# A change to a kernel

A Trainium2 kernel in Tile. Each change is traced through the code before it is run; then its result is given, and at the end why.

## The inputs

From the reference program:

~~~python
D_MODEL = 1024
BATCH = 1
SEQ = 1024
DEPTH = 1
CHUNK = 64
CONV_WIDTH = D_MODEL
CONV_GROUPS = 16
CONV_K = 3
LRU_WIDTH = D_MODEL
LRU_HEADS = 16
LRU_HEAD_DIM = LRU_WIDTH // LRU_HEADS
LRU_CONV_K = 4
LRU_C = 8.0
D_FF = ((-(-8 * D_MODEL // 3)) + 255) // 256 * 256
RMS_EPS = 1e-6
IN_WIDTHS = (CONV_WIDTH, CONV_WIDTH, CONV_WIDTH, LRU_WIDTH, LRU_WIDTH, D_MODEL, D_MODEL)
IN_TOTAL = sum(IN_WIDTHS)
SPLIT_POINTS = tuple(int(v) for v in np.cumsum(IN_WIDTHS)[:-1])
kernel_name = "hybrid_shortconv_rglru_gated_merge"
_drawn_inputs = setup_inputs
def setup_inputs(seed: int = 0) -> dict:
    key = jax.random.key(seed)
    ks = jax.random.split(key, 24)
    f32 = jnp.float32
    nrm = lambda k, shape, fan_in: jax.random.normal(k, shape, f32) * (fan_in ** -0.5)
    x = jax.random.normal(ks[0], (BATCH, SEQ, D_MODEL), f32)
    ln1_g = 1.0 + 0.02 * jax.random.normal(ks[1], (DEPTH, D_MODEL), f32)
    w_in = nrm(ks[2], (DEPTH, D_MODEL, IN_TOTAL), D_MODEL)
    conv_a_w = nrm(ks[3], (DEPTH, CONV_K, CONV_WIDTH), CONV_K)
    conv_b_w = nrm(ks[4], (DEPTH, LRU_CONV_K, LRU_WIDTH), LRU_CONV_K)
    conv_b_b = 0.02 * jax.random.normal(ks[5], (DEPTH, LRU_WIDTH), f32)
    lru_wa = nrm(ks[6], (DEPTH, LRU_HEADS, LRU_HEAD_DIM, LRU_HEAD_DIM), LRU_HEAD_DIM)
    lru_ba = 0.02 * jax.random.normal(ks[7], (DEPTH, LRU_WIDTH), f32)
    lru_wx = nrm(ks[8], (DEPTH, LRU_HEADS, LRU_HEAD_DIM, LRU_HEAD_DIM), LRU_HEAD_DIM)
    lru_bx = 0.02 * jax.random.normal(ks[9], (DEPTH, LRU_WIDTH), f32)
    u = jax.random.uniform(ks[10], (DEPTH, LRU_WIDTH), f32, 0.9, 0.999)
    s = u ** (1.0 / LRU_C)
    lru_lambda = jnp.log(s) - jnp.log1p(-s)
    w_out_a = nrm(ks[11], (DEPTH, CONV_WIDTH, D_MODEL), CONV_WIDTH)
    w_out_b = nrm(ks[12], (DEPTH, LRU_WIDTH, D_MODEL), LRU_WIDTH)
    gate_bias = 0.02 * jax.random.normal(ks[13], (DEPTH, 2, D_MODEL), f32)
    w_o = nrm(ks[14], (DEPTH, D_MODEL, D_MODEL), D_MODEL)
    ln2_g = 1.0 + 0.02 * jax.random.normal(ks[15], (DEPTH, D_MODEL), f32)
    w_ffn_gate = nrm(ks[16], (DEPTH, D_MODEL, D_FF), D_MODEL)
    w_ffn_up = nrm(ks[17], (DEPTH, D_MODEL, D_FF), D_MODEL)
    w_ffn_down = nrm(ks[18], (DEPTH, D_FF, D_MODEL), D_FF)
    final_g = 1.0 + 0.02 * jax.random.normal(ks[19], (D_MODEL,), f32)
    return {"x": x, "ln1_g": ln1_g, "w_in": w_in, "conv_a_w": conv_a_w,
            "conv_b_w": conv_b_w, "conv_b_b": conv_b_b, "lru_wa": lru_wa,
            "lru_ba": lru_ba, "lru_wx": lru_wx, "lru_bx": lru_bx,
            "lru_lambda": lru_lambda, "w_out_a": w_out_a, "w_out_b": w_out_b,
            "gate_bias": gate_bias, "w_o": w_o, "ln2_g": ln2_g,
            "w_ffn_gate": w_ffn_gate, "w_ffn_up": w_ffn_up,
            "w_ffn_down": w_ffn_down, "final_g": final_g}
def setup_inputs(seed=0):
    import zlib
    import numpy as np
    out = dict(_drawn_inputs(seed))
    spreads = {}
    factors = {'ln1_g': 2.743,
     'lru_ba': 59.662,
     'lru_bx': 54.703,
     'gate_bias': 8.0,
     'ln2_g': 12.072,
     'final_g': 8.047,
     'conv_b_b': 4.791}
    for name, (base, spread) in spreads.items():
        noise = np.random.default_rng([zlib.crc32(name.encode()), seed]).standard_normal(out[name].shape)
        drawn = base * np.exp(spread * noise) if base else spread * noise
        out[name] = __import__('jax').numpy.asarray(drawn.astype(out[name].dtype))
    for name, factor in factors.items():
        out[name] = (out[name] * factor).astype(out[name].dtype)
    return out
~~~

## The kernel

This version passes the check below.

~~~python
from contextlib import ExitStack
import concourse.bass as bass
import concourse.tile as tile
from concourse import mybir
from concourse._compat import with_exitstack
F32 = mybir.dt.float32
F32R = mybir.dt.float32r
AF = mybir.ActivationFunctionType
ALU = mybir.AluOpType
P = 128
T = 1024
D = 1024
KT = D // P
HN = 512
NFF = 22
EPS = 1e-6
GROUPS = (5, 5, 5, 4, 3)
V_CA, V_CB, V_CBB, V_BA, V_BX, V_LAM = 0, 24, 56, 64, 72, 80
V_GA, V_GB, V_G1, V_G2, V_GF = 88, 96, 104, 112, 120
NV = 128
C_B, C_C, C_X, C_XB, C_G, C_GA, C_GB = 0, 8, 16, 24, 32, 40, 48
@with_exitstack
def trunk(ctx: ExitStack, tc: tile.TileContext, xT, w_in, w_oa, w_ob, w_o, w_g, w_u, w_d, lru, vec, out):
    nc = tc.nc
    cp = ctx.enter_context(tc.tile_pool(name="cp", bufs=1))
    pa = ctx.enter_context(tc.tile_pool(name="pa", bufs=32))
    pt = ctx.enter_context(tc.tile_pool(name="pt", bufs=11))
    pw = ctx.enter_context(tc.tile_pool(name="pw", bufs=2))
    dr = ctx.enter_context(tc.tile_pool(name="dr", bufs=1, space=bass.MemoryType.DRAM))
    pp = ctx.enter_context(tc.tile_pool(name="pp", bufs=4, space=bass.MemoryType.PSUM))
    cnt = [0]
    def nm(s):
        cnt[0] += 1
        return f"{s}{cnt[0]}"
    def at(s):
        return pa.tile([P, T], F32R, tag="a", name=nm(s))
    def tt(s, dt=F32):
        return pt.tile([P, T], dt, tag="t", name=nm(s))
    def ps():
        return pp.tile([P, T], F32, tag="ps", name=nm("ps"))
    sc = cp.tile([P, NV], F32, name="sc")
    nc.gpsimd.dma_start(sc, vec)
    ones = cp.tile([P, P], F32R, name="ones")
    nc.vector.memset(ones.bitcast(F32), 1.0)
    epst = cp.tile([P, 1], F32, name="epst")
    nc.vector.memset(epst, EPS)
    def col(base, c):
        return sc[:, base + c : base + c + 1]
    def split(src, hi, lo):
        nc.scalar.activation(hi, src, AF.Copy)
        nc.vector.tensor_sub(lo, src, hi.bitcast(F32))
    def load_w(ap, n, dma=None):
        raw = pw.tile([P, n], F32, tag="raw", name=nm("raw"), bufs=3)
        hi = pw.tile([P, n], F32R, tag="whi", name=nm("whi"))
        lo = pw.tile([P, n], F32R, tag="wlo", name=nm("wlo"))
        nc.sync.dma_start(raw, ap)
        split(raw, hi, lo)
        return hi, lo
    def mm_k(pst, w, act, k, kw, start, stop, halves=(0, 1)):
        whi, wlo = w
        ahi, alo = act
        ws = slice(kw * P, (kw + 1) * P)
        for n, (l, r) in enumerate(((wlo, ahi), (whi, alo), (whi, ahi))):
            for h in halves:
                hs = slice(h * HN, (h + 1) * HN)
                nc.tensor.matmul(
                    pst[:, hs], lhsT=l[:, ws], rhs=r[:, hs],
                    start=start and n == 0, stop=stop and n == 2,
                )
    def mm(pst, w, acts):
        n = len(acts)
        for k in range(n):
            mm_k(pst, w, acts[k], k, k, k == 0, k == n - 1)
    def win(c):
        return w_in[c].rearrange("p k m -> p (k m)")
    lam = sc[:, V_LAM : V_LAM + 8]
    sp = cp.tile([P, 8], F32, name="sp")
    e1 = cp.tile([P, 8], F32, name="e1")
    e2 = cp.tile([P, 8], F32, name="e2")
    e3 = cp.tile([P, 8], F32, name="e3")
    cpos = cp.tile([P, 8], F32, name="cpos")
    cneg = cp.tile([P, 8], F32, name="cneg")
    nc.scalar.activation(e1, lam, AF.Abs)
    nc.scalar.activation(e1, e1, AF.Exp, scale=-1.0)
    nc.vector.tensor_scalar(e2, e1, 2.0, None, op0=ALU.add)
    nc.vector.reciprocal(e2, e2)
    nc.vector.tensor_mul(e1, e1, e2)
    nc.vector.tensor_mul(e2, e1, e1)
    nc.vector.tensor_scalar(e3, e2, 2.0 / 17, 2.0 / 15, op0=ALU.mult, op1=ALU.add)
    for d in (13, 11, 9, 7, 5, 3, 1):
        nc.vector.tensor_mul(e3, e3, e2)
        nc.vector.tensor_scalar(e3, e3, 2.0 / d, None, op0=ALU.add)
    nc.vector.tensor_mul(e3, e3, e1)
    nc.vector.tensor_scalar(sp, lam, -1.0, 0.0, op0=ALU.mult, op1=ALU.max)
    nc.vector.tensor_add(sp, sp, e3)
    nc.vector.tensor_scalar(cpos, sp, 8.0, None, op0=ALU.mult)
    nc.vector.tensor_scalar(cneg, sp, -8.0, None, op0=ALU.mult)
    def sum_sq(srcs_done, src, S):
        if srcs_done == 0:
            nc.scalar.activation(S, src, AF.Square)
        else:
            q = tt("sq")
            nc.scalar.activation(q, src, AF.Square)
            nc.gpsimd.tensor_add(S, S, q)
    def rstd(S, R):
        shi, slo = tt("shi", F32R), tt("slo", F32R)
        split(S, shi, slo)
        pst = ps()
        for n, s in enumerate((slo, shi)):
            for h in range(2):
                hs = slice(h * HN, (h + 1) * HN)
                nc.tensor.matmul(pst[:, hs], lhsT=ones, rhs=s[:, hs], start=n == 0, stop=n == 1)
        v, y = tt("v"), tt("y")
        nc.vector.tensor_scalar(v, pst, 1.0 / D, EPS, op0=ALU.mult, op1=ALU.add)
        nc.scalar.activation(y, v, AF.Sqrt)
        nc.vector.reciprocal(R, y)
        nc.vector.tensor_mul(v, v, R)
        nc.vector.scalar_tensor_tensor(v, v, -0.5, R, op0=ALU.mult, op1=ALU.mult)
        nc.vector.scalar_tensor_tensor(R, v, 1.5, R, op0=ALU.add, op1=ALU.mult)
    R = cp.tile([P, T], F32, name="R")
    order = [C_XB + 0, C_XB + 1, C_G + 0]
    S = tt("S")
    h1 = []
    first_w = []
    raws = []
    for c in range(KT):
        xt = tt("x")
        nc.sync.dma_start(xt, xT[c * P : (c + 1) * P, :])
        hi, lo = at("h"), at("h")
        nc.scalar.activation(hi, xt, AF.Copy, scale=col(V_G1, c))
        nc.vector.scalar_tensor_tensor(lo, xt, col(V_G1, c), hi.bitcast(F32), op0=ALU.mult, op1=ALU.subtract)
        h1.append((hi, lo))
        sum_sq(c, xt, S)
        if c < 3:
            raws.append(win(order[c]))
            if c < 2:
                first_w.append(load_w(raws[c], D))
    def conv_taps(u, src, base, nk):
        for k in range(nk - 1):
            sh = nk - 1 - k
            nc.vector.scalar_tensor_tensor(
                u[:, sh:], src[:, : T - sh], base(k), u[:, sh:], op0=ALU.mult, op1=ALU.add
            )
    yB = [None] * KT
    us = [None] * KT
    gel = [None] * KT
    def ev_xb(c):
        def f(p):
            xb, u = tt("xb"), tt("u")
            nc.vector.tensor_mul(xb, p, R)
            nc.scalar.activation(u, xb, AF.Identity, scale=col(V_CB + 24, c), bias=col(V_CBB, c))
            conv_taps(u, xb, lambda k: col(V_CB + 8 * k, c), 4)
            uh, ul = tt("uh", F32R), tt("ul", F32R)
            split(u, uh, ul)
            us[c] = (u, uh, ul)
        return f
    def ev_g(c):
        def f(p):
            g = tt("g")
            nc.vector.tensor_mul(g, p, R)
            nc.scalar.activation(g, g, AF.Gelu_apprx_tanh)
            gel[c] = g
            lru_tail(c)
        return f
    hs_ = [None] * KT
    def lru_core(c, pr, pi):
        u, uh, ul = us[c]
        r, i, a, w = tt("r"), tt("i"), tt("aa"), tt("w")
        nc.scalar.activation(r, pr, AF.Sigmoid, bias=col(V_BA, c))
        nc.scalar.activation(i, pi, AF.Sigmoid, bias=col(V_BX, c))
        nc.gpsimd.tensor_mul(i, i, u)
        nc.scalar.activation(a, r, AF.Exp, scale=cneg[:, c : c + 1])
        nc.scalar.activation(r, r, AF.Tanh, scale=cpos[:, c : c + 1])
        nc.scalar.activation(w, a, AF.Square)
        nc.vector.scalar_tensor_tensor(w, w, 1.0, r, op0=ALU.add, op1=ALU.mult)
        nc.scalar.activation(w, w, AF.Sqrt)
        nc.vector.tensor_mul(w, w, i)
        nc.vector.tensor_tensor_scan(r, a, w, 0.0, op0=ALU.mult, op1=ALU.add)
        hs_[c] = r
    def lru_tail(c):
        if hs_[c] is None or gel[c] is None:
            return
        g = gel[c]
        nc.vector.tensor_mul(g, hs_[c], g)
        hi, lo = at("yb"), at("yb")
        split(g, hi, lo)
        yB[c] = (hi, lo)
    def gates(c, w):
        _, uh, ul = us[c]
        pr, pi = ps(), ps()
        for g, pst in ((0, pr), (1, pi)):
            mm_k(pst, w, (uh, ul), 0, g, True, True)
        lru_core(c, pr, pi)
        lru_tail(c)
    items = []
    def proj(c, ev):
        def f(w):
            p = ps()
            mm(p, w, h1)
            ev(p)
        items.append((win(c), D, f))
    def gate_item(c):
        items.append((lru[c].rearrange("p g m -> p (g m)"), 2 * P, lambda w, c=c: gates(c, w)))
    def first(ws):
        pss = [ps() for _ in range(3)]
        for k in range(KT):
            for p, w in zip(pss, ws):
                mm_k(p, w, h1[k], k, k, k == 0, k == KT - 1)
        rstd(S, R)
        ev_xb(0)(pss[0])
        ev_xb(1)(pss[1])
        ev_g(0)(pss[2])
    first_w.append(load_w(raws[2], D))
    gate_item(0)
    for c in range(2, KT):
        proj(C_XB + c, ev_xb(c))
        proj(C_G + c - 1, ev_g(c - 1))
        gate_item(c - 1)
    proj(C_G + KT - 1, ev_g(KT - 1))
    gate_item(KT - 1)
    dsa = [dr.tile([P, T], F32, name=f"dsa{c}") for c in range(KT)]
    dmb = [dr.tile([P, T], F32, name=f"dmb{c}") for c in range(KT)]
    sgB = [None] * KT
    def ev_gate(m, base, keep):
        def f(p):
            g = tt("sg")
            nc.vector.tensor_mul(g, p, R)
            nc.scalar.activation(g, g, AF.Sigmoid, bias=col(base, m))
            if keep:
                sgB[m] = g
            else:
                nc.gpsimd.dma_start(dsa[m], g)
        return f
    def outb(m):
        def f(w):
            p = ps()
            mm(p, w, yB)
            g = sgB[m]
            nc.vector.tensor_mul(g, g, p)
            nc.gpsimd.dma_start(dmb[m], g)
        items.append((w_ob[m].rearrange("p k m -> p (k m)"), D, f))
    for m in range(KT):
        proj(C_GB + m, ev_gate(m, V_GB, True))
        proj(C_GA + m, ev_gate(m, V_GA, False))
        outb(m)
    yA = [None] * KT
    cxs = [None] * KT
    rr = [None]
    def ev_c(c):
        def f(p):
            if rr[0] is None:
                rr[0] = tt("rr")
                nc.vector.tensor_mul(rr[0], R, R)
            t = tt("c")
            nc.vector.tensor_mul(t, p, rr[0])
            cxs[c] = t
        return f
    def ev_x(c):
        def f(p):
            t = cxs[c]
            nc.vector.tensor_mul(t, t, p)
            cv = tt("cv")
            nc.scalar.activation(cv, t, AF.Copy, scale=col(V_CA + 16, c))
            conv_taps(cv, t, lambda k: col(V_CA + 8 * k, c), 3)
            cxs[c] = cv
        return f
    def ev_b(c):
        def f(p):
            b = tt("b")
            nc.vector.tensor_mul(b, p, R)
            nc.vector.tensor_mul(b, b, cxs[c])
            hi, lo = at("ya"), at("ya")
            split(b, hi, lo)
            yA[c] = (hi, lo)
        return f
    for c in range(KT):
        proj(C_C + c, ev_c(c))
        proj(C_X + c, ev_x(c))
        proj(C_B + c, ev_b(c))
    mg = [None] * KT
    def outa(m):
        def f(w):
            s, b = tt("s"), tt("mb")
            nc.gpsimd.dma_start(s, dsa[m])
            nc.gpsimd.dma_start(b, dmb[m])
            p = ps()
            mm(p, w, yA)
            nc.vector.tensor_mul(s, s, p)
            nc.vector.tensor_add(s, s, b)
            hi, lo = at("mg"), at("mg")
            split(s, hi, lo)
            mg[m] = (hi, lo)
        items.append((w_oa[m].rearrange("p k m -> p (k m)"), D, f))
    for m in range(KT):
        outa(m)
    x2 = [None] * KT
    h2 = [None] * KT
    s2 = [None]
    def wo(m):
        def f(w):
            x = tt("x2")
            nc.gpsimd.dma_start(x, xT[m * P : (m + 1) * P, :])
            p = ps()
            mm(p, w, mg)
            nc.vector.tensor_add(x, x, p)
            x2[m] = x
            hi, lo = at("h2"), at("h2")
            nc.scalar.activation(hi, x, AF.Copy, scale=col(V_G2, m))
            nc.vector.scalar_tensor_tensor(lo, x, col(V_G2, m), hi.bitcast(F32), op0=ALU.mult, op1=ALU.subtract)
            h2[m] = (hi, lo)
            if m == 0:
                s2[0] = tt("S2")
            sum_sq(m, x, s2[0])
        items.append((w_o[m].rearrange("p k m -> p (k m)"), D, f))
    for m in range(KT):
        wo(m)
    mids = [None] * NFF
    gs = [None]
    def ff_g(j):
        def f(w):
            p = ps()
            mm(p, w, h2)
            if j == 0:
                rstd(s2[0], R)
            g = tt("fg")
            nc.vector.tensor_mul(g, p, R)
            nc.scalar.activation(g, g, AF.Silu)
            gs[0] = g
        items.append((w_g[j].rearrange("p k m -> p (k m)"), D, f))
    def ff_u(j):
        def f(w):
            p = ps()
            mm(p, w, h2)
            g = gs[0]
            u = tt("fu")
            nc.vector.tensor_mul(u, p, R)
            nc.vector.tensor_mul(u, u, g)
            hi, lo = at("m"), at("m")
            split(u, hi, lo)
            mids[j] = (hi, lo)
        items.append((w_u[j].rearrange("p k m -> p (k m)"), D, f))
    def down(j0, n):
        for m in range(KT):
            def f(w, m=m):
                p = ps()
                mm(p, w, mids[j0 : j0 + n])
                nc.vector.tensor_add(x2[m], x2[m], p)
            items.append((w_d[m][:, j0 : j0 + n, :].rearrange("p k m -> p (k m)"), n * P, f))
    S3 = [None]
    def down_last(j0, n):
        for m in range(KT):
            def f(w, m=m):
                p = ps()
                mm(p, w, mids[j0 : j0 + n])
                nc.vector.tensor_add(x2[m], x2[m], p)
                if m == 0:
                    S3[0] = tt("S3")
                sum_sq(m, x2[m], S3[0])
            items.append((w_d[m][:, j0 : j0 + n, :].rearrange("p k m -> p (k m)"), n * P, f))
    ends = []
    j0 = 0
    for n in GROUPS:
        ends.append((j0, n))
        j0 += n
    gi = 0
    for j in range(NFF):
        ff_g(j)
        ff_u(j)
        if gi < len(ends) - 1:
            b, n = ends[gi]
            if (gi < len(ends) - 2 and j == b + n) or j == NFF - 1:
                down(b, n)
                gi += 1
    down_last(*ends[-1])
    AHEAD = 2
    loaded = {}
    def ensure(i):
        if i < len(items) and i not in loaded:
            loaded[i] = load_w(items[i][0], items[i][1])
    first(first_w)
    ensure(0)
    for i in range(len(items)):
        for d in range(AHEAD):
            ensure(i + d)
        items[i][2](loaded.pop(i))
    rstd(S3[0], R)
    for m in range(KT):
        nc.vector.scalar_tensor_tensor(x2[m], x2[m], col(V_GF, m), R, op0=ALU.mult, op1=ALU.mult)
        nc.sync.dma_start(out[m * P : (m + 1) * P, :], x2[m])
def kernel(x, ln1_g, w_in, conv_a_w, conv_b_w, conv_b_b, lru_wa, lru_ba, lru_wx, lru_bx, lru_lambda,
           w_out_a, w_out_b, gate_bias, w_o, ln2_g, w_ffn_gate, w_ffn_up, w_ffn_down, final_g):
    import numpy as np
    import concourse.bacc as bacc
    from concourse.bass_utils import run_bass_kernel_spmd
    def cols(a):
        a = np.asarray(a)
        return a.reshape(-1, KT, P).transpose(2, 0, 1).reshape(P, -1)
    def chunks(w):
        w = np.asarray(w)
        k, n = w.shape
        return np.ascontiguousarray(w.reshape(k // P, P, n // P, P).transpose(2, 1, 0, 3))
    vec = np.concatenate(
        [cols(a) for a in (conv_a_w[0], conv_b_w[0], conv_b_b[0], lru_ba[0], lru_bx[0], lru_lambda[0],
                           gate_bias[0], ln1_g[0], ln2_g[0], final_g)], axis=1)
    wa, wx = np.asarray(lru_wa)[0], np.asarray(lru_wx)[0]
    lru = np.zeros((KT, P, 2, P), wa.dtype)
    for c in range(KT):
        for g, w in enumerate((wa, wx)):
            lru[c, :64, g, :64] = w[2 * c]
            lru[c, 64:, g, 64:] = w[2 * c + 1]
    arrays = {
        "xT": np.ascontiguousarray(np.asarray(x)[0].T),
        "w_in": chunks(w_in[0]),
        "w_oa": chunks(w_out_a[0]),
        "w_ob": chunks(w_out_b[0]),
        "w_o": chunks(w_o[0]),
        "w_g": chunks(w_ffn_gate[0]),
        "w_u": chunks(w_ffn_up[0]),
        "w_d": chunks(w_ffn_down[0]),
        "lru": lru,
        "vec": np.ascontiguousarray(vec),
    }
    nc = bacc.Bacc("TRN2", target_bir_lowering=False, num_devices=1)
    args = [nc.dram_tensor(f"in_{n}", a.shape, mybir.dt.from_np(a.dtype), kind="ExternalInput").ap()
            for n, a in arrays.items()]
    o = nc.dram_tensor("out_0", (D, T), F32, kind="ExternalOutput").ap()
    with tile.TileContext(nc) as tc:
        trunk(tc, *args, o)
    r = run_bass_kernel_spmd(nc, [{f"in_{n}": a for n, a in arrays.items()}], core_ids=[0])
    return np.ascontiguousarray(r.results[0]["out_0"].T)[None]
~~~

## The check

Each version is built for the chip and then run in the instruction-level simulator with its race detector on. The run must end, and the outputs must be finite and agree with the reference within bounds. A version can fail by a data race, a semaphore race, a deadlock, NaN or inf, wrong values, a read of memory that it has not written, or a refusal by the build. The simulator fills memory that was never written with NaN and refuses most reads of bytes that still belong to an earlier tile. Tile gives a tile its slot at its first write; tiles of one tag take their slots in the order in which the code first writes them, while other ready work may be reordered; a deadlock over slots is found when the kernel is built.

## Change 1, to the kernel above

~~~diff
--- before.py
+++ after.py
@@ -15,12 +15,13 @@
 NFF = 22
 EPS = 1e-6
 GROUPS = (5, 5, 5, 4, 3)
+PIECES = ((0, 512), (512, 256), (768, 256))
 V_CA, V_CB, V_CBB, V_BA, V_BX, V_LAM = 0, 24, 56, 64, 72, 80
 V_GA, V_GB, V_G1, V_G2, V_GF = 88, 96, 104, 112, 120
 NV = 128
 C_B, C_C, C_X, C_XB, C_G, C_GA, C_GB = 0, 8, 16, 24, 32, 40, 48
 @with_exitstack
-def trunk(ctx: ExitStack, tc: tile.TileContext, xT, w_in, w_oa, w_ob, w_o, w_g, w_u, w_d, lru, vec, out):
+def trunk(ctx: ExitStack, tc: tile.TileContext, xT, w_in, w_first, w_oa, w_ob, w_o, w_g, w_u, w_d, lru, vec, out):
     nc = tc.nc
     cp = ctx.enter_context(tc.tile_pool(name="cp", bufs=1))
     pa = ctx.enter_context(tc.tile_pool(name="pa", bufs=32))
@@ -40,8 +41,8 @@
         return pp.tile([P, T], F32, tag="ps", name=nm("ps"))
     sc = cp.tile([P, NV], F32, name="sc")
     nc.gpsimd.dma_start(sc, vec)
-    ones = cp.tile([P, P], F32R, name="ones")
-    nc.vector.memset(ones.bitcast(F32), 1.0)
+    ones = cp.tile([P, P], F32, name="ones")
+    nc.vector.memset(ones, 1.0)
     epst = cp.tile([P, 1], F32, name="epst")
     nc.vector.memset(epst, EPS)
     def col(base, c):
@@ -73,6 +74,52 @@
             mm_k(pst, w, acts[k], k, k, k == 0, k == n - 1)
     def win(c):
         return w_in[c].rearrange("p k m -> p (k m)")
+    def sum_sq(first, src, S, add):
+        if first:
+            nc.scalar.activation(S, src, AF.Square)
+        else:
+            q = tt("sq")
+            nc.scalar.activation(q, src, AF.Square)
+            add(S, S, q)
+    def sum_all(parts, pst, n=T):
+        for i, s in enumerate(parts):
+            for h in range(0, n, HN):
+                hs = slice(h, min(h + HN, n))
+                nc.tensor.matmul(pst[:, hs], lhsT=ones, rhs=s[:, hs], start=i == 0, stop=i == len(parts) - 1)
+    def rstd(pst, R, n=T):
+        v, y = tt("v")[:, :n], tt("y")[:, :n]
+        nc.scalar.activation(y, pst[:, :n], AF.Ln, scale=1.0 / D, bias=epst[:, 0:1])
+        nc.scalar.activation(y, y, AF.Exp, scale=-0.5)
+        nc.vector.tensor_scalar(v, pst[:, :n], 1.0 / D, EPS, op0=ALU.mult, op1=ALU.add)
+        nc.vector.tensor_mul(v, v, y)
+        nc.vector.scalar_tensor_tensor(v, v, -0.5, y, op0=ALU.mult, op1=ALU.mult)
+        nc.vector.scalar_tensor_tensor(R, v, 1.5, y, op0=ALU.add, op1=ALU.mult)
+    R = cp.tile([P, T], F32, name="R")
+    FIRST = (C_XB + 0, C_G + 0, C_GA + 0)
+    S = tt("S")
+    h1 = []
+    first_ps = [ps() for _ in FIRST]
+    first_s = ps()
+    def load_first(k):
+        w = load_w(w_first[k], len(FIRST) * P)
+        xt = tt("x")
+        nc.sync.dma_start(xt, xT[k * P : (k + 1) * P, :])
+        return w, xt
+    pend = [load_first(0), load_first(1)]
+    for k in range(KT):
+        if k + 2 < KT:
+            pend.append(load_first(k + 2))
+        w, xt = pend.pop(0)
+        hi, lo = at("h"), at("h")
+        nc.scalar.activation(hi, xt, AF.Copy, scale=col(V_G1, k))
+        nc.vector.scalar_tensor_tensor(lo, xt, col(V_G1, k), hi.bitcast(F32), op0=ALU.mult, op1=ALU.subtract)
+        h1.append((hi, lo))
+        sum_sq(k == 0, xt, S, nc.vector.tensor_add)
+        if k == KT - 1:
+            sum_all((S,), first_s)
+            rstd(first_s, R)
+        for n, p in enumerate(first_ps):
+            mm_k(p, w, h1[k], k, n, k == 0, k == KT - 1)
     lam = sc[:, V_LAM : V_LAM + 8]
     sp = cp.tile([P, 8], F32, name="sp")
     e1 = cp.tile([P, 8], F32, name="e1")
@@ -82,59 +129,19 @@
     cneg = cp.tile([P, 8], F32, name="cneg")
     nc.scalar.activation(e1, lam, AF.Abs)
     nc.scalar.activation(e1, e1, AF.Exp, scale=-1.0)
-    nc.vector.tensor_scalar(e2, e1, 2.0, None, op0=ALU.add)
+    nc.gpsimd.tensor_scalar(e2, e1, 2.0, None, op0=ALU.add)
     nc.vector.reciprocal(e2, e2)
-    nc.vector.tensor_mul(e1, e1, e2)
-    nc.vector.tensor_mul(e2, e1, e1)
-    nc.vector.tensor_scalar(e3, e2, 2.0 / 17, 2.0 / 15, op0=ALU.mult, op1=ALU.add)
+    nc.gpsimd.tensor_mul(e1, e1, e2)
+    nc.gpsimd.tensor_mul(e2, e1, e1)
+    nc.gpsimd.tensor_scalar(e3, e2, 2.0 / 17, 2.0 / 15, op0=ALU.mult, op1=ALU.add)
     for d in (13, 11, 9, 7, 5, 3, 1):
-        nc.vector.tensor_mul(e3, e3, e2)
-        nc.vector.tensor_scalar(e3, e3, 2.0 / d, None, op0=ALU.add)
-    nc.vector.tensor_mul(e3, e3, e1)
-    nc.vector.tensor_scalar(sp, lam, -1.0, 0.0, op0=ALU.mult, op1=ALU.max)
-    nc.vector.tensor_add(sp, sp, e3)
-    nc.vector.tensor_scalar(cpos, sp, 8.0, None, op0=ALU.mult)
-    nc.vector.tensor_scalar(cneg, sp, -8.0, None, op0=ALU.mult)
-    def sum_sq(srcs_done, src, S):
-        if srcs_done == 0:
-            nc.scalar.activation(S, src, AF.Square)
-        else:
-            q = tt("sq")
-            nc.scalar.activation(q, src, AF.Square)
-            nc.gpsimd.tensor_add(S, S, q)
-    def rstd(S, R):
-        shi, slo = tt("shi", F32R), tt("slo", F32R)
-        split(S, shi, slo)
-        pst = ps()
-        for n, s in enumerate((slo, shi)):
-            for h in range(2):
-                hs = slice(h * HN, (h + 1) * HN)
-                nc.tensor.matmul(pst[:, hs], lhsT=ones, rhs=s[:, hs], start=n == 0, stop=n == 1)
-        v, y = tt("v"), tt("y")
-        nc.vector.tensor_scalar(v, pst, 1.0 / D, EPS, op0=ALU.mult, op1=ALU.add)
-        nc.scalar.activation(y, v, AF.Sqrt)
-        nc.vector.reciprocal(R, y)
-        nc.vector.tensor_mul(v, v, R)
-        nc.vector.scalar_tensor_tensor(v, v, -0.5, R, op0=ALU.mult, op1=ALU.mult)
-        nc.vector.scalar_tensor_tensor(R, v, 1.5, R, op0=ALU.add, op1=ALU.mult)
-    R = cp.tile([P, T], F32, name="R")
-    order = [C_XB + 0, C_XB + 1, C_G + 0]
-    S = tt("S")
-    h1 = []
-    first_w = []
-    raws = []
-    for c in range(KT):
-        xt = tt("x")
-        nc.sync.dma_start(xt, xT[c * P : (c + 1) * P, :])
-        hi, lo = at("h"), at("h")
-        nc.scalar.activation(hi, xt, AF.Copy, scale=col(V_G1, c))
-        nc.vector.scalar_tensor_tensor(lo, xt, col(V_G1, c), hi.bitcast(F32), op0=ALU.mult, op1=ALU.subtract)
-        h1.append((hi, lo))
-        sum_sq(c, xt, S)
-        if c < 3:
-            raws.append(win(order[c]))
-            if c < 2:
-                first_w.append(load_w(raws[c], D))
+        nc.gpsimd.tensor_mul(e3, e3, e2)
+        nc.gpsimd.tensor_scalar(e3, e3, 2.0 / d, None, op0=ALU.add)
+    nc.gpsimd.tensor_mul(e3, e3, e1)
+    nc.gpsimd.tensor_scalar(sp, lam, -1.0, 0.0, op0=ALU.mult, op1=ALU.max)
+    nc.gpsimd.tensor_add(sp, sp, e3)
+    nc.gpsimd.tensor_scalar(cpos, sp, 8.0, None, op0=ALU.mult)
+    nc.gpsimd.tensor_scalar(cneg, sp, -8.0, None, op0=ALU.mult)
     def conv_taps(u, src, base, nk):
         for k in range(nk - 1):
             sh = nk - 1 - k
@@ -150,7 +157,7 @@
             nc.vector.tensor_mul(xb, p, R)
             nc.scalar.activation(u, xb, AF.Identity, scale=col(V_CB + 24, c), bias=col(V_CBB, c))
             conv_taps(u, xb, lambda k: col(V_CB + 8 * k, c), 4)
-            uh, ul = tt("uh", F32R), tt("ul", F32R)
+            uh, ul = at("uh"), at("ul")
             split(u, uh, ul)
             us[c] = (u, uh, ul)
         return f
@@ -201,23 +208,6 @@
         items.append((win(c), D, f))
     def gate_item(c):
         items.append((lru[c].rearrange("p g m -> p (g m)"), 2 * P, lambda w, c=c: gates(c, w)))
-    def first(ws):
-        pss = [ps() for _ in range(3)]
-        for k in range(KT):
-            for p, w in zip(pss, ws):
-                mm_k(p, w, h1[k], k, k, k == 0, k == KT - 1)
-        rstd(S, R)
-        ev_xb(0)(pss[0])
-        ev_xb(1)(pss[1])
-        ev_g(0)(pss[2])
-    first_w.append(load_w(raws[2], D))
-    gate_item(0)
-    for c in range(2, KT):
-        proj(C_XB + c, ev_xb(c))
-        proj(C_G + c - 1, ev_g(c - 1))
-        gate_item(c - 1)
-    proj(C_G + KT - 1, ev_g(KT - 1))
-    gate_item(KT - 1)
     dsa = [dr.tile([P, T], F32, name=f"dsa{c}") for c in range(KT)]
     dmb = [dr.tile([P, T], F32, name=f"dmb{c}") for c in range(KT)]
     sgB = [None] * KT
@@ -231,6 +221,14 @@
             else:
                 nc.gpsimd.dma_start(dsa[m], g)
         return f
+    gate_item(0)
+    for c in range(1, KT):
+        proj(C_XB + c, ev_xb(c))
+        proj(C_G + c, ev_g(c))
+        if c < KT - 1:
+            proj(C_GA + c, ev_gate(c, V_GA, False))
+        gate_item(c)
+    proj(C_GA + KT - 1, ev_gate(KT - 1, V_GA, False))
     def outb(m):
         def f(w):
             p = ps()
@@ -241,7 +239,6 @@
         items.append((w_ob[m].rearrange("p k m -> p (k m)"), D, f))
     for m in range(KT):
         proj(C_GB + m, ev_gate(m, V_GB, True))
-        proj(C_GA + m, ev_gate(m, V_GA, False))
         outb(m)
     yA = [None] * KT
     cxs = [None] * KT
@@ -310,7 +307,7 @@
             h2[m] = (hi, lo)
             if m == 0:
                 s2[0] = tt("S2")
-            sum_sq(m, x, s2[0])
+            sum_sq(m == 0, x, s2[0], nc.gpsimd.tensor_add)
         items.append((w_o[m].rearrange("p k m -> p (k m)"), D, f))
     for m in range(KT):
         wo(m)
@@ -321,7 +318,9 @@
             p = ps()
             mm(p, w, h2)
             if j == 0:
-                rstd(s2[0], R)
+                q = ps()
+                sum_all((s2[0],), q)
+                rstd(q, R)
             g = tt("fg")
             nc.vector.tensor_mul(g, p, R)
             nc.scalar.activation(g, g, AF.Silu)
@@ -346,17 +345,63 @@
                 mm(p, w, mids[j0 : j0 + n])
                 nc.vector.tensor_add(x2[m], x2[m], p)
             items.append((w_d[m][:, j0 : j0 + n, :].rearrange("p k m -> p (k m)"), n * P, f))
-    S3 = [None]
+    wl = []
+    def load_last(j0, n):
+        for m in range(0, KT, 2):
+            raw = pw.tile([P, T], F32, tag="raw", name=nm("raw"), bufs=3)
+            v = raw[:, : 2 * n * P]
+            for i in range(2):
+                nc.sync.dma_start(v[:, i * n * P : (i + 1) * n * P], w_d[m + i][:, j0 : j0 + n, :].rearrange("p k m -> p (k m)"))
+            hi, lo = at("wh"), at("wl")
+            split(v, hi[:, : 2 * n * P], lo[:, : 2 * n * P])
+            for i in range(2):
+                wl.append((hi[:, i * n * P : (i + 1) * n * P], lo[:, i * n * P : (i + 1) * n * P]))
+    def finish(pend):
+        o, n, xs, ss = pend
+        q = ps()
+        sum_all(ss, q, n)
+        Rp = tt("Rp")[:, :n]
+        rstd(q, Rp, n)
+        for m in range(KT):
+            if m == KT - 1:
+                nc.vector.scalar_tensor_tensor(xs[m], xs[m], col(V_GF, m), Rp, op0=ALU.mult, op1=ALU.mult)
+            elif m % 3 == 2:
+                nc.gpsimd.tensor_mul(xs[m], xs[m], Rp)
+            else:
+                nc.vector.tensor_mul(xs[m], xs[m], Rp)
+            nc.sync.dma_start(out[m * P : (m + 1) * P, o : o + n], xs[m])
     def down_last(j0, n):
-        for m in range(KT):
-            def f(w, m=m):
+        pend = None
+        for pi, (o, c) in enumerate(PIECES):
+            S3 = tt("S3")[:, :c]
+            xs = []
+            for m in range(KT):
                 p = ps()
-                mm(p, w, mids[j0 : j0 + n])
-                nc.vector.tensor_add(x2[m], x2[m], p)
+                for i in range(n):
+                    whi, wlo = wl[m]
+                    ahi, alo = mids[j0 + i]
+                    for z, (l, r) in enumerate(((wlo, ahi), (whi, alo), (whi, ahi))):
+                        nc.tensor.matmul(
+                            p[:, :c], lhsT=l[:, i * P : (i + 1) * P], rhs=r[:, o : o + c],
+                            start=i == 0 and z == 0, stop=i == n - 1 and z == 2,
+                        )
+                x = x2[m][:, o : o + c]
+                nc.vector.tensor_add(x, x, p[:, :c])
+                xs.append(x)
                 if m == 0:
-                    S3[0] = tt("S3")
-                sum_sq(m, x2[m], S3[0])
-            items.append((w_d[m][:, j0 : j0 + n, :].rearrange("p k m -> p (k m)"), n * P, f))
+                    nc.scalar.activation(S3, x, AF.Square)
+                else:
+                    q = tt("sq")[:, :c]
+                    nc.scalar.activation(q, x, AF.Square)
+                    if m < KT - 1:
+                        nc.gpsimd.tensor_add(S3, S3, q)
+                if m < KT - 1:
+                    nc.scalar.activation(x, x, AF.Copy, scale=col(V_GF, m))
+                if m == 1 and pend is not None:
+                    finish(pend)
+                    pend = None
+            pend = (o, c, xs, (S3, q))
+        finish(pend)
     ends = []
     j0 = 0
     for n in GROUPS:
@@ -368,25 +413,23 @@
         ff_u(j)
         if gi < len(ends) - 1:
             b, n = ends[gi]
-            if (gi < len(ends) - 2 and j == b + n) or j == NFF - 1:
+            if gi < len(ends) - 2 and j == b + n:
                 down(b, n)
                 gi += 1
-    down_last(*ends[-1])
+    items.append((None, 0, lambda w: load_last(*ends[-1])))
+    down(*ends[-2])
     AHEAD = 2
     loaded = {}
     def ensure(i):
         if i < len(items) and i not in loaded:
-            loaded[i] = load_w(items[i][0], items[i][1])
-    first(first_w)
-    ensure(0)
+            loaded[i] = load_w(items[i][0], items[i][1]) if items[i][1] else None
+    for p, ev in zip(first_ps, (ev_xb(0), ev_g(0), ev_gate(0, V_GA, False))):
+        ev(p)
     for i in range(len(items)):
         for d in range(AHEAD):
             ensure(i + d)
         items[i][2](loaded.pop(i))
-    rstd(S3[0], R)
-    for m in range(KT):
-        nc.vector.scalar_tensor_tensor(x2[m], x2[m], col(V_GF, m), R, op0=ALU.mult, op1=ALU.mult)
-        nc.sync.dma_start(out[m * P : (m + 1) * P, :], x2[m])
+    down_last(*ends[-1])
 def kernel(x, ln1_g, w_in, conv_a_w, conv_b_w, conv_b_b, lru_wa, lru_ba, lru_wx, lru_bx, lru_lambda,
            w_out_a, w_out_b, gate_bias, w_o, ln2_g, w_ffn_gate, w_ffn_up, w_ffn_down, final_g):
     import numpy as np
@@ -403,6 +446,8 @@
         [cols(a) for a in (conv_a_w[0], conv_b_w[0], conv_b_b[0], lru_ba[0], lru_bx[0], lru_lambda[0],
                            gate_bias[0], ln1_g[0], ln2_g[0], final_g)], axis=1)
     wa, wx = np.asarray(lru_wa)[0], np.asarray(lru_wx)[0]
+    wi = chunks(w_in[0])
+    first = np.ascontiguousarray(wi[[24, 32, 40]].transpose(2, 1, 0, 3)).reshape(KT, P, 3 * P)
     lru = np.zeros((KT, P, 2, P), wa.dtype)
     for c in range(KT):
         for g, w in enumerate((wa, wx)):
@@ -410,7 +455,8 @@
             lru[c, 64:, g, 64:] = w[2 * c + 1]
     arrays = {
         "xT": np.ascontiguousarray(np.asarray(x)[0].T),
-        "w_in": chunks(w_in[0]),
+        "w_in": wi,
+        "w_first": first,
         "w_oa": chunks(w_out_a[0]),
         "w_ob": chunks(w_out_b[0]),
         "w_o": chunks(w_o[0]),
~~~

### Trace

**Step 1. The diff, hunk by hunk.**
- Hunk 1: adds `PIECES` and a `w_first` argument. The pool lines below its context are untouched, so `pa` keeps 32 slots, `pt` 11 and `pp` 4.
- `ones` becomes plain F32, memset directly.
- New `sum_sq`, `sum_all` and `rstd`. The first section streams x and three weight columns together, using `first_ps` (3) and `first_s` (1) in tag "ps", raw/whi/wlo in `pw`, and "a" and "t" tiles.
- Softplus chain moves from vector to gpsimd; the old first section goes.
- `uh, ul` move from tag "t" to tag "a".
- `first()` is removed; GA projections join the XB/G loop, after `ev_gate` is defined.
- wo and ff_g use the new sum functions.
- `load_last` puts the last down weights in "a" tiles. `finish` and the new `down_last` work in column pieces with S3, sq, Rp, v and y in "t".
- The group loop appends `load_last` and `down(15,4)` by hand; `ensure` skips items of size 0.
- Host: `w_first` is built and passed.

**Step 2. Host layout and arguments.** `wi` is (n, p, k, m). `wi[[24, 32, 40]].transpose(2, 1, 0, 3)` gives (k, p, 3, m), reshaped to (8, 128, 384). `mm_k(p, w, h1[k], k, n, ...)` takes columns n*128 of it. Numbers 24, 32 and 40 equal C_XB, C_G and C_GA, the order of `FIRST`. The array order matches the signature.

**Step 3. First loop: three weights alive with two whi slots?** At k=0, `load_first(2)` is written before the matmuls that free w0. whi of w2 waits for w0's release, which needs the k=0 matmuls, which need h1[0]. Those h tiles are in tag "a" and x0 is already loaded, so they are ready work that may go ahead of the blocked split. At k=3 the same holds with w5 waiting on w3. At k=7 nothing is loaded. raw5 waits for w2's split, which needs only the k=0 matmuls. No cycle.

Tag "t" here holds at most x0..x2, S and sq, then y and v: below 11. PSUM holds 3 + 1 = 4 tiles of two banks each, exactly the pool, and `rstd(first_s, R)` holds the last reads of `first_s`, so its slot comes free for the next ps tile.

**Step 4. New rstd arithmetic.** y = exp(-0.5 ln(ms + eps)); then v = ms + eps, v*y, -0.5*v*y*y, and R = (v + 1.5)*y. That is one Newton step for the inverse root. `epst` is memset before the read. Sums of squares are positive, so Ln gets positive input. ACT and DVE may both read PSUM, and each DVE instruction has at most one PSUM input. The ones matmul has F32 on both sides and at most 512 columns per instruction.

**Step 5. Softplus on gpsimd.** All operands (`e1`, `e2`, `e3`, `sp`, `lam`, `cpos`, `cneg`) are SBUF tiles, each partition reading itself. The Trainium skill's ban on Pool touching PSUM is not hit, because no PSUM operand appears.

**Step 6. Tag "a" with uh and ul.** h1 takes 16. At c=0: 16 + 2, then yb0. At c=7: 16 + 14 (yb0..yb6) + 2 (uh7, ul7) = 32, full. yb7 is split only after `lru_core(7)`, which reads the gate matmuls, the last readers of uh7/ul7. So their slots come free first. In `ev_g(c)`, `hs_[c] is None` makes the tail return, so no yb is asked for early. Later: ya 16 + h1 16, mg 16 + yA 16, h2 16 + mg 16. These fit.

**Step 7. Feed-forward order and load_last.** `ends` is (0,5), (5,5), (10,5), (15,4), (19,3). The loop emits down at j = 5, 10 and 15 and leaves gi = 3; `down(*ends[-2])` emits (15,4). At load_last, mids 15..21 use 14 "a" slots and h2 uses 16, so the first wh/wl pair fits and the other 6 tiles wait for h2, freed by the matmuls of `ff_u(21)`. Those precede and do not depend on the weights. The slices are 768 columns, written by two DMAs covering 0..383 and 384..767 before the split reads them.

**Step 8. Tag "t" in wo and ff_g.** x2 takes 8, S2 one, sq one: 10. In `rstd(q, R)`: 8 + S2 + y + v = 11 at worst, and R is in `cp`. Then fg and fu: 10. This fits without relying on S2's release.

**Step 9. Tag "t" in down_last, piece 0.** All eight `x2[m]` stay live to the end, since piece 2 still reads columns 768..1023 of each. That leaves 3 slots. Piece 0 writes S3_0, then sq1..sq7. sq1..sq6 are freed by `nc.gpsimd.tensor_add(S3, S3, q)`; sq7 is kept in `(S3, q)`. At its end: 8 + 2 = 10.

**Step 10. Piece 1, m = 0 and 1.** `nc.scalar.activation(S3, x, AF.Square)` first writes S3_1: 11 live. At m = 1, `q = tt("sq")` wants a twelfth. Does this alone lock? The only releasable tiles are S3_0 and sq7_0, whose last readers are the matmuls of `sum_all(ss, q, n)` in `finish`. Those need a PSUM tile, and the p tiles of m = 0 and 1 are freed by vector adds that need no "t" slot. The matmuls are ready and may move ahead, so both slots come free. sq1 of piece 1 takes one: 8 + S3_1 + sq1 = 10.

**Step 11. finish of piece 0.** Though `tt("Rp")` is called first, slots are given at first write, so the order is y, v, Rp.
- Ln writes y: 8 + S3_1 + sq1 + y = 11.
- `tensor_scalar(v, ...)` needs a slot. sq1 is freed by its gpsimd add, so 8 + S3_1 + y + v = 11.
- `nc.vector.scalar_tensor_tensor(R, v, 1.5, y, ...)` with R = Rp is Rp's first write: a twelfth tile.

Which of the eleven could be released before it? v and y are inputs of this very instruction, so they are released only after it. S3_1 is read by later adds and by `finish` of piece 1, which comes after. Its first write precedes Rp's in tag order, so it cannot be postponed. Each x2[m] is still multiplied by Rp and used by later pieces. Nothing can be freed: Rp's write waits for a slot that only instructions at or after it release. Narrow pieces do not help, because `tt("Rp")[:, :n]` still takes a whole slot.

**Step 12. The same place in the last finish.** After piece 2 no new S3 exists. Once S3_2 and sq7 are freed it is 8 + y + v + Rp = 11, which would fit. The overflow belongs to the finishes nested in a following piece.

**Step 13. Remaining places.** Matmul starts and stops in `down_last` are single groups per ps tile. `finish` scales by g only at m = 7; the others were scaled by the Copy after their square. Values would agree. SBUF pools did not grow.

**Step 14. Weighing.** The only fault found is the twelve-tile need on 11 slots of tag "t" at Rp's first write in piece 1. It follows from live ranges alone, so it holds on any schedule that keeps tag order. The forecast is a slot deadlock found while the kernel is built, with nothing earlier expected to fail.

Verdict before the run: it deadlocks (chance of passing: 4 in 100).

### Result

The version deadlocked.

~~~text
DeadlockException: Deadlock detected!
Tile Rp1048_9404 (needed by I-9412, InstTensorScalarPtr from kernel.py::96) is waiting for a slot of tag 't' of pool 'pt' (bufs=11); all of that tag's slots are held by S31043_9372, v1049_9405, x2562_4901, x2570_4965, x2578_5030, x2586_5095, x2594_5160, x2602_5225, x2610_5290, x2618_5355, y1050_9406.
If the tiles on a line above must be live at the same time, raise bufs= for their tag or give some of them another tag.
  line 473, in kernel: with tile.TileContext(nc) as tc:
~~~

## Trying a fix

Step 11 found it. Eight x2 tiles, S31043, v1049 and y1050 hold all 11 slots of tag 't' when I-9412 first writes Rp1048. The repair tried here holds Rp elsewhere; `R` in `cp` is idle after the last `ff_u` and costs no space.

~~~diff
--- before.py
+++ after.py
@@ -361,5 +361,5 @@
         q = ps()
         sum_all(ss, q, n)
-        Rp = tt("Rp")[:, :n]
+        Rp = R[:, o : o + n]
         rstd(q, Rp, n)
         for m in range(KT):
~~~

The nested finish now peaks at eight x2 tiles, S3, y and v: 11 of 11, and v and y leave before the next sq needs a slot. R is last read by `ff_u(21)`, and the pieces write disjoint columns of it, so its old contents are not needed. No pool grows. The remaining risk is a hidden numeric fault or race in the rest of the large change, which no run has yet tested. Chance of passing: 88 in 100.

The patched version passed the check.

The run confirms that holding `Rp` in columns of `R` removes the deadlock and gives accepted values; the patched version was not run on a chip. It cures the fault: the twelfth tile is gone, and the pieces use disjoint columns. The whole change is kept. Tag `t` still peaks at 11 of 11, so the `sq` of m = 2 waits for `v` or `y`; moving those two elsewhere would loosen that.

## Why change 1 failed

A tag needs as many slots as tiles that must be live together, and a slice of a tile takes a whole slot. The code's live ranges and the message decide it. In the passing kernel the final result was `R` in pool `cp`, outside tag `t`, and the last `rstd` ran once, after all the down projections, so no next sum was open.

On a chip. The build stops while the instructions are being ordered, so no program exists and nothing reaches a chip.

The trace in hindsight. The forecast was right, and by the real cause. Steps 9 to 11 decided it and hold: the eight persistent tiles, the next piece's open sum, and the first-write order `y`, `v`, `Rp`.

The result also settles the question of step 10: the holders include neither piece 0's `S3` nor any `sq`, so the sums did move ahead and free those slots, as the step argued. The patched version passed with everything else in the change in place, which agrees with steps 3, 6 and 7. It does not test the count of step 12, because `Rp` no longer takes a slot of tag `t`. Step 13 named no second fault, and none showed.

To carry over. When a final normalisation is nested inside the next piece of a split output, count the slots of its tag at the result's first write: persistent tiles, the next piece's open accumulator, both temporaries and the result itself, each a whole slot even when sliced.
